# A change to a kernel

A Trainium2 kernel in Tile. Each change is traced through the code before it is run; then its result is given, and at the end why.

## The inputs

From the reference program:

~~~python
D_MODEL = 1024
BATCH = 1
SEQ = 512
DEPTH = 1
MEM_LEN = 256
MOBA_HEADS = 8
MOBA_HEAD_DIM = 64
MOBA_BLOCK = 256
MOBA_TOPK = 3
FOX_HEADS = 8
FOX_HEAD_DIM = 64
MEM_HEADS = 4
MEM_HEAD_DIM = 128
Q_BLOCK = 128
ROPE_THETA = 500000.0
ROPE_FRACTION_DIV = 4
N_BRANCHES = 3
D_FF = ((-((-8 * D_MODEL) // 3)) + 255) // 256 * 256
NORM_EPS = 1e-6
MOBA_WIDTH = MOBA_HEADS * MOBA_HEAD_DIM
FOX_WIDTH = FOX_HEADS * FOX_HEAD_DIM
MEM_WIDTH = MEM_HEADS * MEM_HEAD_DIM
IN_SIZES = (MOBA_WIDTH,) * 3 + (FOX_WIDTH,) * 3 + (FOX_HEADS, MEM_WIDTH) + (D_MODEL,) * N_BRANCHES
D_IN = sum(IN_SIZES)
kernel_name = "hybrid_moba_fox_memory_layer"
_drawn_inputs = setup_inputs
def setup_inputs(seed: int = 0) -> dict:
    key = jax.random.key(seed)
    ks = jax.random.split(key, 24)
    L = DEPTH
    def normal(k, shape, scale):
        return jax.random.normal(k, shape, jnp.float32) * scale
    def gain(k, shape):
        return 1.0 + 0.1 * jax.random.normal(k, shape, jnp.float32)
    return {
        "x": normal(ks[0], (BATCH, SEQ, D_MODEL), 1.0),
        "mem": normal(ks[1], (BATCH, MEM_LEN, D_MODEL), 1.0),
        "g_mix": gain(ks[2], (L, D_MODEL)),
        "w_in": normal(ks[3], (L, D_MODEL, D_IN), D_MODEL ** -0.5),
        "b_forget": 4.0 + 0.5 * jax.random.normal(ks[4], (L, FOX_HEADS), jnp.float32),
        "g_q_moba": gain(ks[5], (L, MOBA_HEAD_DIM)),
        "g_k_moba": gain(ks[6], (L, MOBA_HEAD_DIM)),
        "g_q_fox": gain(ks[7], (L, FOX_HEAD_DIM)),
        "g_k_fox": gain(ks[8], (L, FOX_HEAD_DIM)),
        "g_q_mem": gain(ks[9], (L, MEM_HEAD_DIM)),
        "g_k_mem": gain(ks[10], (L, MEM_HEAD_DIM)),
        "g_mem": gain(ks[11], (L, D_MODEL)),
        "w_mem_kv": normal(ks[12], (L, D_MODEL, 2 * MEM_WIDTH), D_MODEL ** -0.5),
        "w_br_moba": normal(ks[13], (L, MOBA_WIDTH, D_MODEL), MOBA_WIDTH ** -0.5),
        "w_br_fox": normal(ks[14], (L, FOX_WIDTH, D_MODEL), FOX_WIDTH ** -0.5),
        "w_br_mem": normal(ks[15], (L, MEM_WIDTH, D_MODEL), MEM_WIDTH ** -0.5),
        "w_out": normal(ks[16], (L, D_MODEL, D_MODEL), D_MODEL ** -0.5),
        "g_ffn": gain(ks[17], (L, D_MODEL)),
        "w_gate": normal(ks[18], (L, D_MODEL, D_FF), D_MODEL ** -0.5),
        "w_up": normal(ks[19], (L, D_MODEL, D_FF), D_MODEL ** -0.5),
        "w_down": normal(ks[20], (L, D_FF, D_MODEL), D_FF ** -0.5),
    }
def setup_inputs(seed=0):
    import zlib
    import numpy as np
    out = dict(_drawn_inputs(seed))
    spreads = {}
    factors = {'g_q_moba': 5.983,
     'g_k_moba': 5.891,
     'g_q_fox': 4.584,
     'g_k_fox': 4.977,
     'g_q_mem': 8.0,
     'g_k_mem': 8.0,
     'g_mem': 6.234}
    for name, (base, spread) in spreads.items():
        noise = np.random.default_rng([zlib.crc32(name.encode()), seed]).standard_normal(out[name].shape)
        drawn = base * np.exp(spread * noise) if base else spread * noise
        out[name] = jnp.asarray(drawn.astype(out[name].dtype))
    for name, factor in factors.items():
        out[name] = (out[name] * factor).astype(out[name].dtype)
    return out
~~~

## The kernel

This version passes the check below.

~~~python
from collections import deque
from contextlib import ExitStack
import numpy as np
import concourse.bass as bass
import concourse.tile as tile
from concourse import mybir
from concourse._compat import with_exitstack
from concourse.masks import make_identity
F32 = mybir.dt.float32
F32R = mybir.dt.float32r
AF = mybir.ActivationFunctionType
OP = mybir.AluOpType
AX = mybir.AxisListType
P = 128
S = 512
NT = S // P
M = 256
MT = M // P
D = 1024
KD = D // P
DFF = 2816
KF = DFF // P
EPS = 1e-6
BIG = 1e30
SLOT = 1056
NSLOT = 47
Q_M, K_M, V_M, Q_F, K_F, V_F, Q_C, A_M, A_F, A_C = (
    0, 512, 1024, 1536, 2048, 2560, 3080, 3592, 4616, 5640)
PASSES = ((0, 0), (0, 1), (1, 0))
def f32(ap):
    return ap.bitcast(F32)
@with_exitstack
def hybrid_layer(ctx, tc, rope, x, mem, g_mix, w_in, b_forget, g_q_moba, g_k_moba, g_q_fox,
                 g_k_fox, g_q_mem, g_k_mem, g_mem, w_mem_kv, w_br_moba, w_br_fox, w_br_mem,
                 w_out, g_ffn, w_gate, w_up, w_down, out):
    nc = tc.nc
    act, dve, pool, pe = nc.scalar, nc.vector, nc.gpsimd, nc.tensor
    consts = ctx.enter_context(tc.tile_pool(name="consts", bufs=1))
    U = ctx.enter_context(tc.tile_pool(name="u", bufs=1))
    small = ctx.enter_context(tc.tile_pool(name="small", bufs=6))
    psum = ctx.enter_context(tc.tile_pool(name="psum", bufs=1, space=bass.MemoryType.PSUM))
    dram = ctx.enter_context(tc.tile_pool(name="dram", bufs=1, space=bass.MemoryType.DRAM))
    ctx.enter_context(tc.manual_schedule())
    def slot(name, dt=F32):
        return U.tile([P, SLOT], dt, name=name, tag="u", bufs=NSLOT)
    table = [None]
    def use_table(name):
        if table[0] != name:
            act.preload_act_table_set(name)
            table[0] = name
    halves = {}
    def half_slot(name):
        t = halves.pop(name, None)
        if t is not None:
            return t[:, 512:1024]
        halves[name] = t = slot(name)
        return t[:, :512]
    BANKS = {"m": 3, "a": 5}
    def bank(tag):
        return psum.tile([P, 512], F32, name="ps_" + tag, tag=tag, bufs=BANKS[tag])
    def sm(name, w, bufs=6):
        return small.tile([P, w], F32, name=name, tag=name, bufs=bufs)
    def dsrc(t, offset, pattern):
        return bass.AP(tensor=t.tensor, offset=t.offset + offset, ap=pattern)
    pieces = []
    def plan_cols(w, rows, ncols, col, width):
        for k in range(0, rows // P, 4):
            pieces.append((dsrc(w, k * P * ncols + col, [[ncols, P], [P * ncols, 4], [1, width]]),
                           4, width))
    DIN = w_in.shape[2]
    for c in (0, 256):
        plan_cols(w_mem_kv, D, 1024, c, 256)
    for c in (512, 768):
        plan_cols(w_mem_kv, D, 1024, c, 256)
    for c in (0, 256):
        plan_cols(w_in, D, DIN, Q_C + c, 256)
    def plan_gates(a, wb, chunks):
        for c in chunks:
            plan_cols(w_in, D, DIN, a + 256 * c, 256)
            plan_cols(wb, 512, D, 256 * c, 256)
    for b in (Q_M, K_M, V_M):
        plan_cols(w_in, D, DIN, b, 256)
    plan_gates(A_C, w_br_mem, (0, 1))
    for b in (Q_M, K_M, V_M):
        plan_cols(w_in, D, DIN, b + 256, 256)
    plan_gates(A_C, w_br_mem, (2, 3))
    plan_cols(w_in, D, DIN, V_F + 256, 264)
    plan_cols(w_in, D, DIN, Q_F + 256, 256)
    plan_cols(w_in, D, DIN, K_F + 256, 256)
    plan_gates(A_M, w_br_moba, (0, 1))
    for b in (Q_F, K_F, V_F):
        plan_cols(w_in, D, DIN, b, 256)
    plan_gates(A_M, w_br_moba, (2, 3))
    plan_gates(A_F, w_br_fox, (0, 1, 2, 3))
    for c in range(0, D, 256):
        plan_cols(w_out, D, D, c, 256)
    for c in range(0, DFF, 256):
        plan_cols(w_gate, D, DFF, c, 256)
        plan_cols(w_up, D, DFF, c, 256)
    for k in range(KF):
        pieces.append((dsrc(w_down, k * P * D, [[D, P], [1, D]]), 1, D))
    raws, split = {}, {}
    st = {"load": 0, "split": 0, "take": 0}
    RAW_AHEAD = 3
    def load_next():
        i = st["load"]
        if i >= len(pieces):
            return
        src, nk, w = pieces[i]
        r = slot("w_raw")
        dst = r[:, :nk * w] if nk == 1 else r[:, :nk * w].rearrange("p (k c) -> p k c", k=nk)
        nc.sync.dma_start(dst, src)
        raws[i] = r
        st["load"] += 1
    def split_next():
        i = st["split"]
        if i >= len(pieces):
            return
        _, nk, w = pieces[i]
        n = nk * w
        if i not in split:
            split[i] = slot("w_hi", F32R), slot("w_lo", F32R)
            c = slice(0, n // 2)
        else:
            c = slice(n // 2, n)
        r, (hi, lo) = raws[i], split[i]
        act.activation(hi[:, c], r[:, c], AF.Copy)
        pend.append(lambda: dve.tensor_tensor(lo[:, c], r[:, c], f32(hi[:, c]), op=OP.subtract))
        if c.start:
            run_pend()
            raws.pop(i)
            split[i] = tuple(t[:, :n].rearrange("p (k c) -> p k c", k=nk) for t in (hi, lo))
            st["split"] += 1
            load_next()
    def take(n):
        while st["split"] < st["take"] + n:
            split_next()
        run_pend()
        got = [split.pop(st["take"] + j) for j in range(n)]
        st["take"] += n
        return got
    side = deque()
    deferred = []
    pace = {"credit": 0.0, "ns": 0, "n": 0}
    QUANTUM = 1300
    AHEAD = 2
    pend = []
    def run_pend():
        for fn in pend:
            fn()
        pend.clear()
    def run_due():
        due = [d for d in deferred if d[0] <= 1]
        deferred[:] = [[d[0] - 1, d[1]] for d in deferred if d[0] > 1]
        for d in due:
            d[1]()
    def tick():
        if st["split"] < st["take"] + AHEAD:
            split_next()
        run_due()
        if side:
            pace["credit"] += side[0][0]
            while pace["credit"] >= 1 and side:
                pace["credit"] -= 1
                side.popleft()[1]()
        if not side:
            pace["credit"] = 0.0
        run_pend()
    def mm(ps, lhsT, rhs, n, start, stop):
        if pace["ns"] >= QUANTUM:
            pace["ns"] = 0
            tick()
        pe.matmul(ps, lhsT, rhs, start=start, stop=stop)
        pace["ns"] += n * 0.42
    def flush_side():
        while side:
            side.popleft()[1]()
            run_due()
            run_pend()
        for _ in range(2):
            run_due()
            run_pend()
    def beside(steps, rate):
        side.extend((rate, fn) for fn in steps)
    def later(n, fn):
        deferred.append([n, fn])
    def evac_split(hi, lo, src, scale=None, late=False):
        if scale is None:
            act.activation(hi, src, AF.Copy)
            def low():
                dve.tensor_tensor(lo, src, f32(hi), op=OP.subtract)
        else:
            act.activation(hi, src, AF.Copy, scale=scale)
            def low():
                dve.scalar_tensor_tensor(lo, src, scale, f32(hi), op0=OP.mult, op1=OP.subtract)
        if late:
            pend.append(low)
        else:
            low()
    def rsqrt(ss, inv_n, w, delay=0):
        v, y0, a, r = sm("rv", 16), sm("ry", 16), sm("ra", 16), sm("rr", 16)
        v, y0, a, r = v[:, :w], y0[:, :w], a[:, :w], r[:, :w]
        def estimate():
            dve.tensor_scalar(v, ss, inv_n, EPS, op0=OP.mult, op1=OP.add)
            use_table("natural_log_exp_and_others")
            act.activation(a, v, AF.Ln)
            act.activation(y0, a, AF.Exp, scale=-0.5)
        def newton():
            dve.tensor_tensor(a, y0, y0, op=OP.mult)
            dve.scalar_tensor_tensor(a, a, -0.5, v, op0=OP.mult, op1=OP.mult)
            dve.scalar_tensor_tensor(r, a, 1.5, y0, op0=OP.add, op1=OP.mult)
        if delay:
            later(delay, estimate)
            later(delay + 1, newton)
        else:
            estimate()
            newton()
        return r
    use_table("natural_log_exp_and_others")
    grow_mem = consts.tile([8, P], F32, name="grow_mem")
    nc.scalar.dma_start(grow_mem, g_mem.rearrange("o (k p) -> (o k) p", p=P))
    mem_h, x_t = [], []
    def load_mem(half):
        r = slot("mem_h")
        v = r[:, :1024].rearrange("p (t d) -> p t d", t=MT)
        nc.sync.dma_start(v, mem[0, :, half * 512:(half + 1) * 512].rearrange("(t p) d -> p t d", p=P))
        mem_h.append(v)
    def load_x():
        r = slot("x_t")
        t = len(x_t)
        nc.sync.dma_start(r[:, :D], x[0, t * P:(t + 1) * P, :])
        x_t.append(r)
    load_mem(0)
    load_next()
    load_mem(1)
    for _ in range(3):
        load_next()
    load_x()
    ident = consts.tile([P, P], F32, name="ident")
    make_identity(nc, ident)
    NG = 22
    GMIX, GFFN, GQF, GQM, GQC, GKF, GKM, GKC = 0, 8, 16, 17, 18, 19, 20, 21
    grow = consts.tile([NG, P], F32, name="grow")
    nc.sync.dma_start(grow[0:8], g_mix.rearrange("o (k p) -> (o k) p", p=P))
    nc.sync.dma_start(grow[8:16], g_ffn.rearrange("o (k p) -> (o k) p", p=P))
    for r, g in ((GQF, g_q_fox), (GQM, g_q_moba), (GKF, g_k_fox), (GKM, g_k_moba)):
        nc.sync.dma_start(grow[r:r + 1].rearrange("o (a d) -> o a d", a=2),
                            dsrc(g, 0, [[64, 1], [0, 2], [1, 64]]))
    nc.sync.dma_start(grow[GQC:GQC + 1], g_q_mem)
    nc.sync.dma_start(grow[GKC:GKC + 1], g_k_mem)
    load_x()
    rope_t = consts.tile([P, NT, 32], F32, name="rope_t")
    nc.gpsimd.dma_start(rope_t, rope)
    grot = consts.tile([P, 2, 16], F32, name="grot")
    nc.gpsimd.dma_start(grot[:, 0], dsrc(g_q_moba, 0, [[0, P], [1, 16]]))
    nc.gpsimd.dma_start(grot[:, 1], dsrc(g_k_moba, 0, [[0, P], [1, 16]]))
    bfor = consts.tile([P, 8], F32, name="bfor")
    nc.gpsimd.dma_start(bfor, dsrc(b_forget, 0, [[0, P], [1, 8]]))
    mz = consts.tile([P, 512], F32, name="mz")
    pool.memset(mz, 0.0)
    pool.affine_select(mz[:, 384:512], mz[:, 384:512], pattern=[[-1, P]], compare_op=OP.is_ge,
                       fill=BIG, base=0, channel_multiplier=1)
    gcol_mem = consts.tile([P, 8], F32, name="gcol_mem")
    gcol = consts.tile([P, NG], F32, name="gcol")
    cg = consts.tile([P, 2, NT, 16], F32, name="cg")
    sg = consts.tile([P, 2, NT, 16], F32, name="sg")
    tp = bank("a")
    pe.transpose(tp[:, :8], grow_mem, ident[:8, :8])
    dve.tensor_copy(gcol_mem, tp[:, :8])
    mhT = []
    def turn_mem(half):
        banks = [bank("a"), bank("a")]
        mslots = [slot("mhT", F32R) for _ in range(2)]
        for b in range(2):
            for kk in range(2):
                for t in range(MT):
                    k = 2 * b + kk
                    pe.transpose(banks[b][:, kk * 256 + t * P:kk * 256 + (t + 1) * P],
                                 mem_h[half][:, t, k * P:(k + 1) * P], ident)
        for kk in range(2):
            for b in range(2):
                k = 4 * half + 2 * b + kk
                hi, lo = (mslots[b][:, kk * 512 + o:kk * 512 + o + 256] for o in (0, 256))
                evac_split(hi, lo, banks[b][:, kk * 256:(kk + 1) * 256], gcol_mem[:, k:k + 1])
        for b in range(2):
            for kk in range(2):
                mhT.append(tuple(mslots[b][:, kk * 512 + o:kk * 512 + o + 256] for o in (0, 256)))
    def mem_rms():
        ssp, ssm = sm("ssp", 4, 1), sm("ssm", 2, 1)
        for t in range(MT):
            for half in range(2):
                sq = half_slot("sqm")
                act.activation(sq, mem_h[half][:, t, :], AF.Square,
                               accum_out=ssp[:, 2 * t + half:2 * t + half + 1])
        dve.tensor_reduce(ssm, ssp.rearrange("p (t a) -> p t a", a=2), axis=AX.X, op=OP.add)
        return rsqrt(ssm, 1.0 / D, 2)
    def small_gains():
        tg = bank("a")
        pe.transpose(tg[:, :NG], grow, ident[:NG, :NG])
        dve.tensor_copy(gcol, tg[:, :NG])
        for a in (0, 64):
            dve.memset(gcol[a:a + 16, GQM:GQM + 1], 1.0)
            dve.memset(gcol[a:a + 16, GKM:GKM + 1], 1.0)
        dve.tensor_scalar(gcol[:, GQF:GQM + 1], gcol[:, GQF:GQM + 1], -(64.0 ** -0.5), None, op0=OP.mult)
        dve.tensor_scalar(gcol[:, GQC:GQC + 1], gcol[:, GQC:GQC + 1], -(128.0 ** -0.5), None, op0=OP.mult)
        for j in range(2):
            g = grot[:, j:j + 1, :].to_broadcast([P, NT, 16])
            pool.tensor_tensor(cg[:, j], rope_t[:, :, 0:16], g, op=OP.mult)
            for a in (0, 8):
                g8 = grot[:, j:j + 1, 8 - a:16 - a].to_broadcast([P, NT, 8])
                pool.tensor_tensor(sg[:, j, :, a:a + 8], rope_t[:, :, 16 + a:24 + a], g8, op=OP.mult)
    def tok_group(lhs, t, W, n, tag="m"):
        ps = bank(tag)
        nk = len(lhs)
        for k in range(nk):
            for a, b in PASSES:
                mm(ps[:, :n], lhs[k][a][:, t * P:(t + 1) * P], W[k // 4][b][:, k % 4, :n], n,
                   (k == 0 and (a, b) == PASSES[0]), (k == nk - 1 and (a, b) == PASSES[-1]))
        return ps
    def mem_groups(first=False):
        ps = [bank("m"), bank("m")]
        for half in range(2):
            W = take(1)[0]
            for t in range(MT):
                for k in range(4 * half, 4 * half + 4):
                    for a, b in PASSES:
                        mm(ps[t][:, :256], mhT[k][a][:, t * P:(t + 1) * P], W[b][:, k % 4, :], 256,
                           (k == 0 and (a, b) == PASSES[0]), (k == KD - 1 and (a, b) == PASSES[-1]))
                if first and half == 0 and t == 0:
                    turn_mem(1)
        return ps
    def head_chunk(lhs, ntok, d, kind, gc, dst, blk0, scale=None, lag=8, pre=None):
        if lhs is not None:
            W = take(2)
        nh = 256 // d
        raw = slot("raw")
        ss = sm("ss", 16, 4)
        for t in range(ntok):
            ps = tok_group(lhs, t, W, 256) if lhs is not None else pre[t]
            r = raw[:, t * 256:(t + 1) * 256]
            if scale is None:
                act.activation(r, ps[:, :256], AF.Copy)
            else:
                act.activation(r, ps[:, :256], AF.Copy, scale=scale[:, t:t + 1])
            sq = small.tile([P, 256], F32, name="sq", tag="sq", bufs=2)
            act.activation(sq, r, AF.Square)
            pend.append(lambda t=t, sq=sq: dve.tensor_reduce(
                ss[:, t * nh:(t + 1) * nh], sq.rearrange("p (h d) -> p h d", h=nh),
                axis=AX.X, op=OP.add))
            if t == ntok - 1:
                w = ntok * nh
                rs = rsqrt(ss[:, :w], 1.0 / d, w, 2)
                def norm(t0, t1):
                    n = (t1 - t0) * nh
                    r3 = raw[:, t0 * 256:t1 * 256].rearrange("p (g d) -> p g d", d=d)
                    pool.tensor_tensor(r3, r3, rs[:, t0 * nh:t1 * nh, None].to_broadcast([P, n, d]),
                                       op=OP.mult)
                def rotate():
                    j = 0 if gc == GQM else 1
                    r4 = raw[:, :ntok * 256].rearrange("p (t h d) -> p t h d", t=ntok, h=nh)
                    tmp = small.tile([P, ntok, nh, 16], F32, name="rtmp", tag="rtmp", bufs=2)
                    for a in (0, 8):
                        pool.tensor_tensor(
                            tmp[:, :, :, a:a + 8], r4[:, :, :, 8 - a:16 - a],
                            sg[:, j, :, None, a:a + 8].to_broadcast([P, ntok, nh, 8]), op=OP.mult)
                    pool.tensor_tensor(r4[:, :, :, :16], r4[:, :, :, :16],
                                       cg[:, j, :, None, :].to_broadcast([P, ntok, nh, 16]), op=OP.mult)
                    pool.tensor_tensor(r4[:, :, :, :16], r4[:, :, :, :16], tmp, op=OP.add)
                later(4, lambda: norm(0, 2))
                if ntok == NT:
                    later(5, lambda: norm(2, 4))
                if kind == "rope":
                    later(6, rotate)
                def turn_pair(blk):
                    tb = bank("a")
                    for tt in range(ntok):
                        pe.transpose(tb[:, tt * P:(tt + 1) * P],
                                     raw[:, tt * 256 + blk * P:tt * 256 + (blk + 1) * P], ident)
                    g = gcol[:, gc:gc + 1]
                    if gc in (GQM, GQF):
                        o = slot("qT", F32R)
                        dst[blk0 + blk] = o
                        o2 = [(o[:, 0:512], o[:, 0:512]), (o[:, 512:1024], o[:, 512:1024])]
                    else:
                        ks = [slot("kT", F32R), slot("kT", F32R)]
                        dst[blk0 + blk] = ks
                        o2 = [(k[:, 0:512], k[:, 512:1024]) for k in ks]
                    for h, (hi, lo) in enumerate(o2):
                        r = slice(64 * h, 64 * h + 64)
                        act.activation(hi[r], tb[r], AF.Copy, scale=g[r])
                    for h, (hi, lo) in enumerate(o2):
                        r = slice(64 * h, 64 * h + 64)
                        q = slice(64 - 64 * h, 128 - 64 * h)
                        dve.scalar_tensor_tensor(lo[q if gc in (GQM, GQF) else r], tb[r], g[r],
                                                 f32(hi[r]), op0=OP.mult, op1=OP.subtract)
                    if gc not in (GQM, GQF):
                        def double():
                            nc.gpsimd.dma_start(ks[0][64:128, :1024], ks[0][0:64, :1024])
                            nc.gpsimd.dma_start(ks[1][0:64, :1024], ks[1][64:128, :1024])
                        later(1, double)
                def turn(blk):
                    if d == 64:
                        return turn_pair(blk)
                    tb = bank("a")
                    w = ntok * P
                    for tt in range(ntok):
                        pe.transpose(tb[:, tt * P:(tt + 1) * P],
                                     raw[:, tt * 256 + blk * P:tt * 256 + (blk + 1) * P], ident)
                    o = slot("qkT", F32R)
                    evac_split(o[:, :w], o[:, w:2 * w], tb[:, :w], gcol[:, gc:gc + 1])
                    dst[blk0 + blk] = (o[:, :w], o[:, w:2 * w])
                later(lag, lambda: turn(0))
                later(lag + 1, lambda: turn(1))
    QC, KC, VC = {}, {}, {}
    QM, KM, VM = {}, {}, {}
    QF, KF_, VF = {}, {}, {}
    hT = []
    def prep_x(t):
        ssx = sm("ssx", 1, 4)
        junk = slot("junk")
        act.activation(junk[:, :D], x_t[t][:, :D], AF.Square, accum_out=ssx)
        r = rsqrt(ssx, 1.0 / D, 1)
        pool.tensor_scalar(x_t[t][:, :D], x_t[t][:, :D], r, 1.0, op0=OP.mult, op1=OP.mult)
    def turn_x(k):
        tb = bank("a")
        for t in range(NT):
            pe.transpose(tb[:, t * P:(t + 1) * P], x_t[t][:, k * P:(k + 1) * P], ident)
        o = slot("hT", F32R)
        evac_split(o[:, :512], o[:, 512:1024], tb, gcol[:, GMIX + k:GMIX + k + 1])
        hT.append((o[:, :512], o[:, 512:1024]))
    def idle():
        pass
    beside([idle] * 4 + [lambda: prep_x(0), lambda: prep_x(1), small_gains, idle, idle,
                         lambda: prep_x(2), lambda: prep_x(3), idle]
           + [lambda k=k: turn_x(k) for k in range(KD)], 1.0)
    turn_mem(0)
    for c in range(2):
        pre = mem_groups(c == 0)
        if c == 0:
            load_x()
            load_x()
            rs_mem = mem_rms()
        head_chunk(None, MT, 128, "plain", GKC, KC, 2 * c, scale=rs_mem, lag=6, pre=pre)
    vslots = [slot("memv", F32R) for _ in range(MT)]
    for c in range(2):
        pre = mem_groups()
        for t in range(MT):
            ps = pre[t]
            hi, lo = (vslots[t][:, o + c * 256:o + (c + 1) * 256] for o in (0, 512))
            evac_split(hi, lo, ps[:, :256], rs_mem[:, t:t + 1])
    flush_side()
    for c in range(2):
        head_chunk(hT, NT, 128, "plain", GQC, QC, 2 * c)
    YC, YM, YF = {}, {}, {}
    def mem_attention():
        state = {}
        def scores(h, u):
            ps = bank("a")
            for i2 in range(2):
                i = 2 * u + i2
                for a, b in PASSES:
                    pe.matmul(ps[:, i2 * 256:(i2 + 1) * 256], QC[h][a][:, i * P:(i + 1) * P],
                              KC[h][b], start=(a, b) == PASSES[0], stop=(a, b) == PASSES[-1])
            state["s", h, u] = ps
        def softmax(h, u):
            ps = state.pop(("s", h, u))
            pt = half_slot("p_t")
            mn, sume, rc = sm("mn", 2), sm("se", 2), sm("rc", 2)
            dve.tensor_reduce(mn, ps.rearrange("p (a b) -> p a b", a=2), axis=AX.X, op=OP.min)
            state["p", h, u] = pt, ps, mn, sume, rc
        def exps(h, u):
            pt, ps, mn, sume, rc = state["p", h, u]
            for i2 in range(2):
                act.activation(pt[:, i2 * 256:(i2 + 1) * 256], ps[:, i2 * 256:(i2 + 1) * 256], AF.Exp,
                               scale=-1.0, bias=mn[:, i2:i2 + 1], accum_out=sume[:, i2:i2 + 1])
            def scale():
                dve.reciprocal(rc, sume)
                for i2 in range(2):
                    c = slice(i2 * 256, (i2 + 1) * 256)
                    pool.tensor_scalar(pt[:, c], pt[:, c], rc[:, i2:i2 + 1], 1.0, op0=OP.mult,
                                       op1=OP.mult)
            later(1, scale)
        def turn(h, u):
            if u == 0:
                state["t", h] = slot("memph", F32R), slot("mempl", F32R)
            pt = state.pop(("p", h, u))[0]
            tb = bank("a")
            for j in range(2):
                for i2 in range(2):
                    pe.transpose(tb[:, j * 256 + i2 * P:j * 256 + (i2 + 1) * P],
                                 pt[:, i2 * 256 + j * P:i2 * 256 + (j + 1) * P], ident)
            hi, lo = (t[:, :1024].rearrange("p (j q) -> p j q", j=2)[:, :, u * 256:(u + 1) * 256]
                      for t in state["t", h])
            evac_split(hi, lo, tb.rearrange("p (j q) -> p j q", j=2), late=True)
        def values(h):
            PT = state.pop(("t", h))
            yb = bank("a")
            for j in range(2):
                for a, b in PASSES:
                    pe.matmul(yb, vslots[j][:, a * 512 + h * P:a * 512 + (h + 1) * P],
                              PT[b][:, j * 512:(j + 1) * 512],
                              start=(j == 0 and (a, b) == PASSES[0]),
                              stop=(j == 1 and (a, b) == PASSES[-1]))
            o = slot("yT", F32R)
            evac_split(o[:, :512], o[:, 512:1024], yb, late=True)
            YC[h] = (o[:, :512], o[:, 512:1024])
        units = [(h, u) for h in range(4) for u in range(2)]
        steps = []
        for n in range(len(units) + 4):
            def step(n=n):
                if n < len(units):
                    scores(*units[n])
                    softmax(*units[n])
                if 0 <= n - 4 < len(units) and units[n - 4][1] == 1:
                    values(units[n - 4][0])
                if 0 <= n - 2 < len(units):
                    turn(*units[n - 2])
                if n < len(units):
                    exps(*units[n])
            steps.append(step)
        return steps
    def attention(pairs, Q, K, V, Y, bias):
        state = {}
        def scores(p, s, i):
            nk = (i + 1) * P
            n = max(256, nk)
            ps = bank("a")
            for b in range(2):
                pe.matmul(ps[:, :n], Q[p][:, s * 512 + i * P:s * 512 + (i + 1) * P],
                          K[p][s][:, b * 512:b * 512 + n], start=b == 0, stop=b == 1)
            state["s", p, s, i] = ps
        def softmax(p, s, i):
            nk = (i + 1) * P
            ps = state.pop(("s", p, s, i))
            pt = half_slot("p_t")
            mn, sume, rc = sm("mn", 2), sm("se", 2), sm("rc", 2)
            mn, sume, rc = mn[:, :1], sume[:, :1], rc[:, :1]
            if bias is None:
                dve.tensor_tensor_reduce(pt[:, :nk], ps[:, :nk], mz[:, 384 - i * P:512], op0=OP.add,
                                         op1=OP.min, scale=1.0, scalar=3e38, accum_out=mn)
            else:
                cb = bias[2 * p + s]
                first = 3e38
                if i:
                    m0 = sm("m0", 1)
                    dve.tensor_tensor_reduce(pt[:, :i * P], ps[:, :i * P], cb[:, :i * P], op0=OP.add,
                                             op1=OP.min, scale=1.0, scalar=3e38, accum_out=m0)
                    first = m0
                dve.tensor_tensor_reduce(pt[:, i * P:nk], ps[:, i * P:nk],
                                         cb[:, 512 + i * P:512 + nk], op0=OP.add, op1=OP.min,
                                         scale=1.0, scalar=first, accum_out=mn)
            state["p", p, s, i] = pt, mn, sume, rc
        def exps(p, s, i):
            nk = (i + 1) * P
            pt, mn, sume, rc = state["p", p, s, i]
            act.activation(pt[:, :nk], pt[:, :nk], AF.Exp, scale=-1.0, bias=mn, accum_out=sume)
            def scale():
                dve.reciprocal(rc, sume)
                pool.tensor_scalar(pt[:, :nk], pt[:, :nk], rc, 1.0, op0=OP.mult, op1=OP.mult)
            later(1, scale)
        def turn(p, s, i):
            half = i // 2
            if i % 2 == 0:
                if half == 0:
                    t = slot("pt0", F32R)[:, :1024].rearrange("p (a j q) -> p a j q", a=2, j=2)
                    state["t", p, s, half] = t[:, 0], t[:, 1]
                else:
                    state["t", p, s, half] = tuple(
                        slot("pt1", F32R)[:, :1024].rearrange("p (j q) -> p j q", j=4)
                        for _ in range(2))
                for t in state["t", p, s, half]:
                    pool.memset(f32(t[:, i + 1, 0:P]), 0.0)
            pt = state.pop(("p", p, s, i))[0]
            tb = bank("a")
            for j in range(i + 1):
                pe.transpose(tb[:, j * P:(j + 1) * P], pt[:, j * P:(j + 1) * P], ident)
            o = (i % 2) * P
            hi, lo = (t[:, :i + 1, o:o + P] for t in state["t", p, s, half])
            evac_split(hi, lo, tb[:, :(i + 1) * P].rearrange("p (j q) -> p j q", q=P), late=True)
        def values(p, s, half):
            PT = state.pop(("t", p, s, half))
            nj = 2 * half + 2
            yb = bank("a")
            for j in range(nj):
                for b in range(2):
                    pe.matmul(yb[:, :256], V[p][:, j, 2 * s:2 * s + 2, :], PT[b][:, j, :],
                              start=(j == 0 and b == 0), stop=(j == nj - 1 and b == 1))
            if (s, half) == (0, 0):
                state["y", p] = half_slot("y32")
            y32 = state["y", p]
            own, oth = slice(64 * s, 64 * s + 64), slice(64 - 64 * s, 128 - 64 * s)
            c = slice(half * 256, half * 256 + 256)
            act.activation(y32[own, c], yb[oth, :256], AF.Copy)
            pend.append(lambda: dve.tensor_tensor(y32[own, c], yb[own, :256], y32[own, c], op=OP.add))
            if (s, half) == (1, 1):
                def finish():
                    o = slot("yT", F32R)
                    evac_split(o[:, :512], o[:, 512:1024], y32, late=True)
                    Y[p] = (o[:, :512], o[:, 512:1024])
                later(1, finish)
                state.pop(("y", p))
        units = [(p, s, 2 * half + e) for p in pairs for half in range(2) for s in range(2)
                 for e in range(2)]
        LAG = 4
        steps = []
        for n in range(len(units) + LAG + 2):
            def step(n=n):
                if n < len(units):
                    scores(*units[n])
                    softmax(*units[n])
                m = n - LAG - 2
                if 0 <= m < len(units) and units[m][2] % 2 == 1:
                    p, s, i = units[m]
                    values(p, s, i // 2)
                m += 2
                if 0 <= m < len(units):
                    turn(*units[m])
                if n < len(units):
                    exps(*units[n])
            steps.append(step)
        return steps
    def v_chunk(V, pairs, n=256, extra=None):
        W = take(2)
        for p in pairs:
            V[p] = slot("v", F32R)[:, :1024].rearrange("p (j s d) -> p j s d", j=4, s=4)
        for t in range(NT):
            ps = tok_group(hT, t, W, n)
            for a, p in enumerate(pairs):
                src = ps[:, a * P:(a + 1) * P].rearrange("p (s d) -> p s d", s=2)
                evac_split(V[p][:, t, 0:4:3, :], V[p][:, t, 1:3, :], src, late=True)
            if extra is not None:
                extra(t, ps)
    acc, mg = {}, {}
    def feat_group(W, f, rhs, ps, c0=0, n=512):
        nk = len(rhs)
        for k in range(nk):
            for a, b in PASSES:
                mm(ps[:, c0:c0 + n], W[k // 4][a][:, k % 4, f * P:(f + 1) * P],
                   rhs[k][b][:, c0:c0 + n], n,
                   (k == 0 and (a, b) == PASSES[0]), (k == nk - 1 and (a, b) == PASSES[-1]))
    def gate_chunk(bi, Y, jc):
        if bi == 0:
            acc[jc] = slot("acc")
        W = take(2)
        th = slot("th")
        for f in range(2):
            ps = bank("m")
            feat_group(W, f, hT, ps)
            use_table("exp_and_others")
            act.activation(th[:, f * 512:(f + 1) * 512], ps, AF.Tanh, scale=0.5)
        W = take(1)
        if any(p not in Y for p in range(4)):
            flush_side()
        rhs = [Y[p] for p in range(4)]
        for f in range(2):
            ps = bank("m")
            feat_group(W, f, rhs, ps)
            t = th[:, f * 512:(f + 1) * 512]
            a = acc[jc][:, f * 512:(f + 1) * 512]
            if bi == 0:
                dve.scalar_tensor_tensor(a, t, 1.0, ps, op0=OP.add, op1=OP.mult)
                continue
            dve.scalar_tensor_tensor(t, t, 1.0, ps, op0=OP.add, op1=OP.mult)
            if bi == 1:
                pool.tensor_tensor(a, a, t, op=OP.add)
                continue
            dve.tensor_tensor(a, a, t, op=OP.add)
            o = slot("mg", F32R)
            hi, lo = o[:, :512], o[:, 512:1024]
            act.activation(hi, a, AF.Copy, scale=0.5)
            dve.scalar_tensor_tensor(lo, a, 0.5, f32(hi), op0=OP.mult, op1=OP.subtract)
            mg[2 * jc + f] = (hi, lo)
    head_chunk(hT, NT, 64, "rope", GQM, QM, 0)
    beside(mem_attention(), 0.75)
    head_chunk(hT, NT, 64, "rope", GKM, KM, 0)
    v_chunk(VM, (0, 1))
    later(2, lambda: beside(attention((0, 1), QM, KM, VM, YM, None), 0.5))
    for jc in (0, 1):
        gate_chunk(0, YC, jc)
    head_chunk(hT, NT, 64, "rope", GQM, QM, 2)
    head_chunk(hT, NT, 64, "rope", GKM, KM, 2)
    v_chunk(VM, (2, 3))
    later(2, lambda: beside(attention((2, 3), QM, KM, VM, YM, None), 0.5))
    for jc in (2, 3):
        gate_chunk(0, YC, jc)
    z = consts.tile([P, NT, 8], F32, name="z")
    bias = {}
    def forget(t, ps):
        dve.tensor_tensor(z[:, t, :], ps[:, 256:264], bfor, op=OP.add)
        if t == NT - 1:
            w = NT * 8
            zf = z.rearrange("p t h -> p (t h)")
            a, e, s, q, r = (small.tile([P, w], F32, name="lf" + str(j), tag="lf" + str(j), bufs=1)
                             for j in range(5))
            def f1():
                act.activation(a, zf, AF.Abs)
                act.activation(e, a, AF.Exp, scale=-1.0)
            def f2():
                dve.tensor_scalar(a, e, 2.0, None, op0=OP.add)
                dve.reciprocal(s, a)
                dve.tensor_tensor(s, s, e, op=OP.mult)
                dve.tensor_tensor(q, s, s, op=OP.mult)
                dve.tensor_scalar(r, q, 1.0 / 17, 1.0 / 15, op0=OP.mult, op1=OP.add)
            def f3(ns):
                for n in ns:
                    dve.tensor_tensor(r, r, q, op=OP.mult)
                    dve.tensor_scalar(r, r, 1.0 / n, None, op0=OP.add)
            def f4():
                dve.scalar_tensor_tensor(r, r, 2.0, s, op0=OP.mult, op1=OP.mult)
                dve.scalar_tensor_tensor(r, zf, 0.0, r, op0=OP.min, op1=OP.subtract)
            def cum():
                tb = bank("a")
                for tt in range(NT):
                    pe.transpose(tb[:8, tt * P:(tt + 1) * P], r[:, tt * 8:(tt + 1) * 8], ident)
                c = slot("cum")
                dve.memset(c[:8, 512:1024], 0.0)
                dve.tensor_tensor_scan(c[:8, 0:512], tb[:8, :], c[:8, 512:1024], initial=0.0,
                                       op0=OP.add, op1=OP.add)
                cd = dram.tile([8, 512], F32, name="cum_d")
                nc.scalar.dma_start(cd, c[:8, 0:512])
                state_c.append(cd)
            later(1, f1)
            later(2, f2)
            for j, n in enumerate((13, 11, 9, 7, 5, 3, 1)):
                later(3 + j, lambda n=n: f3((n,)))
            later(10, f4)
            later(12, cum)
    state_c = []
    def load_bias(h):
        b = bias[h] = slot("ckb")
        nc.scalar.dma_start(b[:, :512], state_c[0][h:h + 1, :].to_broadcast([P, 512]))
    def mask_bias(h):
        b = bias[h]
        pool.tensor_tensor(b[:, 512:1024].rearrange("p (a k) -> p a k", a=4),
                           b[:, :512].rearrange("p (a k) -> p a k", a=4),
                           mz[:, None, 384:512].to_broadcast([P, 4, P]), op=OP.add)
    v_chunk(VF, (2, 3), 264, forget)
    head_chunk(hT, NT, 64, "plain", GQF, QF, 2)
    head_chunk(hT, NT, 64, "plain", GKF, KF_, 2)
    for h in (4, 5, 6, 7):
        load_bias(h)
    for h in (4, 5, 6, 7):
        later(h, lambda h=h: mask_bias(h))
    later(10, lambda: beside(attention((2, 3), QF, KF_, VF, YF, bias), 0.65))
    for jc in (0, 1):
        gate_chunk(1, YM, jc)
    head_chunk(hT, NT, 64, "plain", GQF, QF, 0)
    head_chunk(hT, NT, 64, "plain", GKF, KF_, 0)
    for h in (0, 1, 2, 3):
        load_bias(h)
    v_chunk(VF, (0, 1))
    for h in (0, 1, 2, 3):
        later(h + 1, lambda h=h: mask_bias(h))
    later(2, lambda: beside(attention((0, 1), QF, KF_, VF, YF, bias), 0.85))
    for jc in (2, 3):
        gate_chunk(1, YM, jc)
    for jc in range(4):
        gate_chunk(2, YF, jc)
    use_table("natural_log_exp_and_others")
    mgl = [mg[j] for j in range(KD)]
    x1 = []
    for t in range(NT):
        r = slot("x1")
        nc.sync.dma_start(r[:, :D], x[0, t * P:(t + 1) * P, :])
        x1.append(r)
    ss2 = consts.tile([P, NT, 4], F32, name="ss2")
    def out_group(t, c, W):
        ps = tok_group(mgl, t, W, 256)
        xs = x1[t][:, c * 256:(c + 1) * 256]
        dve.tensor_tensor(xs, ps[:, :256], xs, op=OP.add)
        sq = small.tile([P, 256], F32, name="sq", tag="sq", bufs=2)
        act.activation(sq, xs, AF.Square, accum_out=ss2[:, t, c:c + 1])
    for c in range(2):
        W = take(2)
        for t in range(NT):
            out_group(t, c, W)
    W2, W3 = take(2), take(2)
    h2 = {}
    h2T = []
    def norm2(t):
        s1 = sm("s1", 1, 4)
        dve.tensor_reduce(s1, ss2[:, t, :], axis=AX.X, op=OP.add)
        r = rsqrt(s1, 1.0 / D, 1)
        h2[t] = slot("h2")
        dve.tensor_scalar(h2[t][:, :D], x1[t][:, :D], r, None, op0=OP.mult)
    def turn2(u):
        for b4, tag in enumerate("aaaa"):
            tb = bank(tag)
            for k2 in range(2):
                k = 2 * b4 + k2
                for t2 in range(2):
                    o = k2 * 256 + t2 * P
                    pe.transpose(tb[:, o:o + P], h2[2 * u + t2][:, k * P:(k + 1) * P], ident)
            for k2 in range(2):
                k = 2 * b4 + k2
                if u == 0:
                    o = slot("h2T", F32R)
                    h2T.append((o[:, :512], o[:, 512:1024]))
                hi, lo = (a[:, u * 256:(u + 1) * 256] for a in h2T[k])
                evac_split(hi, lo, tb[:, k2 * 256:(k2 + 1) * 256], gcol[:, GFFN + k:GFFN + k + 1])
    for t in range(NT):
        out_group(t, 2, W2)
        out_group(t, 3, W3)
        norm2(t)
        if t == 2:
            turn2(0)
    use_table("silu_and_others")
    gT = []
    def glu(sl, ps_g):
        act.activation(sl, ps_g, AF.Silu)
    def glu_end(sl, ps_u):
        dve.tensor_tensor(sl, sl, ps_u, op=OP.mult)
        o = slot("gT", F32R)
        evac_split(o[:, :512], o[:, 512:1024], sl)
        gT.append((o[:, :512], o[:, 512:1024]))
    Wg, Wu = take(2), take(2)
    ps4 = [bank("m"), bank("m"), bank("m"), bank("a")]
    for half in range(2):
        for n, (W, f) in enumerate(((Wg, 0), (Wg, 1), (Wu, 0), (Wu, 1))):
            feat_group(W, f, h2T, ps4[n], half * 256, 256)
            if half == 0 and n == 1:
                turn2(1)
    sl = slot("silu")
    for f in range(2):
        glu(sl[:, f * 512:(f + 1) * 512], ps4[f])
    for f in range(2):
        glu_end(sl[:, f * 512:(f + 1) * 512], ps4[2 + f])
    for c in range(1, DFF // 256):
        Wg = take(2)
        sl = slot("silu")
        for f in range(2):
            ps = bank("m")
            feat_group(Wg, f, h2T, ps)
            glu(sl[:, f * 512:(f + 1) * 512], ps)
        Wu = take(2)
        for f in range(2):
            ps = bank("m")
            feat_group(Wu, f, h2T, ps)
            glu_end(sl[:, f * 512:(f + 1) * 512], ps)
    accs = [bank(tag) for tag in "aaaaammm"]
    TAIL = 6
    def down(t, n, k, W):
        ps = accs[2 * t + n]
        for a, b in PASSES:
            mm(ps, gT[k][a][:, t * P:(t + 1) * P], W[b][:, 0, n * 512:(n + 1) * 512], 512,
               (k == 0 and (a, b) == PASSES[0]), (k == KF - 1 and (a, b) == PASSES[-1]))
    for k in range(KF - TAIL):
        W = take(1)[0]
        for t in range(NT):
            for n in range(2):
                down(t, n, k, W)
    Ws = take(TAIL)
    for t in range(NT):
        for n in range(2):
            for j in range(TAIL):
                down(t, n, KF - TAIL + j, Ws[j])
            o = slot("o")
            dve.tensor_tensor(o[:, :512], accs[2 * t + n], x1[t][:, n * 512:(n + 1) * 512], op=OP.add)
            nc.sync.dma_start(out[0, t * P:(t + 1) * P, n * 512:(n + 1) * 512], o[:, :512])
def rope_table():
    half, rot = 8, 16
    inv = (np.float32(1.0) / (np.float32(500000.0) ** (
        np.arange(half, dtype=np.float32) * np.float32(2.0) / np.float32(rot)))).astype(np.float32)
    ang = np.arange(S, dtype=np.float32)[:, None] * inv[None, :]
    cos, sin = np.cos(ang), np.sin(ang)
    t = np.concatenate([cos, cos, -sin, sin], axis=1).astype(np.float32)
    return np.ascontiguousarray(t.reshape(NT, P, 32).transpose(1, 0, 2))
_INS = ['x', 'mem', 'g_mix', 'w_in', 'b_forget', 'g_q_moba', 'g_k_moba', 'g_q_fox', 'g_k_fox',
        'g_q_mem', 'g_k_mem', 'g_mem', 'w_mem_kv', 'w_br_moba', 'w_br_fox', 'w_br_mem', 'w_out',
        'g_ffn', 'w_gate', 'w_up', 'w_down']
_OUTS = [((1, 512, 1024), 'float32')]
def kernel(**inputs):
    import concourse.bacc as _bacc
    from concourse.bass_utils import run_bass_kernel_spmd as _run
    nc = _bacc.Bacc("TRN2", target_bir_lowering=False, num_devices=1)
    arrays, args = {}, []
    rope = rope_table()
    arrays["const_rope"] = rope
    args.append(nc.dram_tensor("const_rope", rope.shape, F32, kind="ExternalInput").ap())
    for name in _INS:
        a = np.ascontiguousarray(inputs[name])
        arrays[f"in_{name}_dram"] = a
        args.append(nc.dram_tensor(f"in_{name}_dram", a.shape, mybir.dt.from_np(a.dtype),
                                   kind="ExternalInput").ap())
    for i, (shape, dtype) in enumerate(_OUTS):
        dt = mybir.dt.from_np(np.dtype(dtype))
        args.append(nc.dram_tensor(f"out_{i}_dram", shape, dt, kind="ExternalOutput").ap())
    with tile.TileContext(nc) as tc:
        hybrid_layer(tc, *args)
    r = _run(nc, [arrays], core_ids=[0])
    return r.results[0]["out_0_dram"]
~~~

## The check

Each version is built for the chip and then run in the instruction-level simulator with its race detector on. The run must end, and the outputs must be finite and agree with the reference within bounds. A version can fail by a data race, a semaphore race, a deadlock, NaN or inf, wrong values, a read of memory that it has not written, or a refusal by the build. The simulator fills memory that was never written with NaN and refuses most reads of bytes that still belong to an earlier tile. Tile gives a tile its slot at its first write; tiles of one tag take their slots in the order in which the code first writes them, while other ready work may be reordered; a deadlock over slots is found when the kernel is built.

## Change 1, to the kernel above

~~~diff
--- before.py
+++ after.py
@@ -197,10 +197,16 @@
             pend.append(low)
         else:
             low()
-    def rsqrt(ss, inv_n, w, delay=0):
+    def rsqrt(ss, inv_n, w, delay=0, rows=None, nh=1):
         v, y0, a, r = sm("rv", 16), sm("ry", 16), sm("ra", 16), sm("rr", 16)
         v, y0, a, r = v[:, :w], y0[:, :w], a[:, :w], r[:, :w]
+        def by_rows(o, i):
+            o3, i3 = (q.rearrange("p (t h) -> p t h", h=nh) for q in (o, i))
+            dve.tensor_tensor(o3, i3, rows[:, :, None].to_broadcast([P, w // nh, nh]), op=OP.mult)
         def estimate():
+            if rows is not None:
+                by_rows(ss, ss)
+                by_rows(ss, ss)
             dve.tensor_scalar(v, ss, inv_n, EPS, op0=OP.mult, op1=OP.add)
             use_table("natural_log_exp_and_others")
             act.activation(a, v, AF.Ln)
@@ -209,6 +215,8 @@
             dve.tensor_tensor(a, y0, y0, op=OP.mult)
             dve.scalar_tensor_tensor(a, a, -0.5, v, op0=OP.mult, op1=OP.mult)
             dve.scalar_tensor_tensor(r, a, 1.5, y0, op0=OP.add, op1=OP.mult)
+            if rows is not None:
+                by_rows(r, r)
         if delay:
             later(delay, estimate)
             later(delay + 1, newton)
@@ -285,15 +293,10 @@
         for b in range(2):
             for kk in range(2):
                 mhT.append(tuple(mslots[b][:, kk * 512 + o:kk * 512 + o + 256] for o in (0, 256)))
-    def mem_rms():
-        ssp, ssm = sm("ssp", 4, 1), sm("ssm", 2, 1)
-        for t in range(MT):
-            for half in range(2):
-                sq = half_slot("sqm")
-                act.activation(sq, mem_h[half][:, t, :], AF.Square,
-                               accum_out=ssp[:, 2 * t + half:2 * t + half + 1])
-        dve.tensor_reduce(ssm, ssp.rearrange("p (t a) -> p t a", a=2), axis=AX.X, op=OP.add)
-        return rsqrt(ssm, 1.0 / D, 2)
+    ssp, ssm = sm("ssp", 4, 1), sm("ssm", 2, 1)
+    def mem_square(t, half):
+        act.activation(half_slot("sqm"), mem_h[half][:, t, :], AF.Square,
+                       accum_out=ssp[:, 2 * t + half:2 * t + half + 1])
     def small_gains():
         tg = bank("a")
         pe.transpose(tg[:, :NG], grow, ident[:NG, :NG])
@@ -317,7 +320,7 @@
                 mm(ps[:, :n], lhs[k][a][:, t * P:(t + 1) * P], W[k // 4][b][:, k % 4, :n], n,
                    (k == 0 and (a, b) == PASSES[0]), (k == nk - 1 and (a, b) == PASSES[-1]))
         return ps
-    def mem_groups(first=False):
+    def mem_groups():
         ps = [bank("m"), bank("m")]
         for half in range(2):
             W = take(1)[0]
@@ -326,10 +329,8 @@
                     for a, b in PASSES:
                         mm(ps[t][:, :256], mhT[k][a][:, t * P:(t + 1) * P], W[b][:, k % 4, :], 256,
                            (k == 0 and (a, b) == PASSES[0]), (k == KD - 1 and (a, b) == PASSES[-1]))
-                if first and half == 0 and t == 0:
-                    turn_mem(1)
         return ps
-    def head_chunk(lhs, ntok, d, kind, gc, dst, blk0, scale=None, lag=8, pre=None):
+    def head_chunk(lhs, ntok, d, kind, gc, dst, blk0, lag=8, pre=None, rows=None):
         if lhs is not None:
             W = take(2)
         nh = 256 // d
@@ -338,10 +339,7 @@
         for t in range(ntok):
             ps = tok_group(lhs, t, W, 256) if lhs is not None else pre[t]
             r = raw[:, t * 256:(t + 1) * 256]
-            if scale is None:
-                act.activation(r, ps[:, :256], AF.Copy)
-            else:
-                act.activation(r, ps[:, :256], AF.Copy, scale=scale[:, t:t + 1])
+            act.activation(r, ps[:, :256], AF.Copy)
             sq = small.tile([P, 256], F32, name="sq", tag="sq", bufs=2)
             act.activation(sq, r, AF.Square)
             pend.append(lambda t=t, sq=sq: dve.tensor_reduce(
@@ -349,7 +347,8 @@
                 axis=AX.X, op=OP.add))
             if t == ntok - 1:
                 w = ntok * nh
-                rs = rsqrt(ss[:, :w], 1.0 / d, w, 2)
+                e = 2 if rows is None else 4
+                rs = rsqrt(ss[:, :w], 1.0 / d, w, e, rows=rows, nh=nh)
                 def norm(t0, t1):
                     n = (t1 - t0) * nh
                     r3 = raw[:, t0 * 256:t1 * 256].rearrange("p (g d) -> p g d", d=d)
@@ -366,11 +365,11 @@
                     pool.tensor_tensor(r4[:, :, :, :16], r4[:, :, :, :16],
                                        cg[:, j, :, None, :].to_broadcast([P, ntok, nh, 16]), op=OP.mult)
                     pool.tensor_tensor(r4[:, :, :, :16], r4[:, :, :, :16], tmp, op=OP.add)
-                later(4, lambda: norm(0, 2))
+                later(e + 2, lambda: norm(0, 2))
                 if ntok == NT:
-                    later(5, lambda: norm(2, 4))
+                    later(e + 3, lambda: norm(2, 4))
                 if kind == "rope":
-                    later(6, rotate)
+                    later(e + 4, rotate)
                 def turn_pair(blk):
                     tb = bank("a")
                     for tt in range(ntok):
@@ -415,12 +414,17 @@
     QM, KM, VM = {}, {}, {}
     QF, KF_, VF = {}, {}, {}
     hT = []
-    def prep_x(t):
-        ssx = sm("ssx", 1, 4)
-        junk = slot("junk")
-        act.activation(junk[:, :D], x_t[t][:, :D], AF.Square, accum_out=ssx)
-        r = rsqrt(ssx, 1.0 / D, 1)
+    ssx = sm("ssx", NT, 1)
+    def square_x(t):
+        act.activation(slot("junk")[:, :D], x_t[t][:, :D], AF.Square, accum_out=ssx[:, t:t + 1])
+    def scale_x(t):
+        r = rsx[t // 2][:, t % 2:t % 2 + 1]
         pool.tensor_scalar(x_t[t][:, :D], x_t[t][:, :D], r, 1.0, op0=OP.mult, op1=OP.mult)
+    rsx = {}
+    def rms_x(half):
+        rsx[half] = rsqrt(ssx[:, 2 * half:2 * half + 2], 1.0 / D, 2, 1)
+        later(3, lambda: scale_x(2 * half))
+        later(3, lambda: scale_x(2 * half + 1))
     def turn_x(k):
         tb = bank("a")
         for t in range(NT):
@@ -430,17 +434,26 @@
         hT.append((o[:, :512], o[:, 512:1024]))
     def idle():
         pass
-    beside([idle] * 4 + [lambda: prep_x(0), lambda: prep_x(1), small_gains, idle, idle,
-                         lambda: prep_x(2), lambda: prep_x(3), idle]
+    rs_mem = sm("rsm", MT, 1)
+    def rms_mem():
+        dve.tensor_reduce(ssm, ssp.rearrange("p (t a) -> p t a", a=2), axis=AX.X, op=OP.add)
+        r = rsqrt(ssm, 1.0 / D, 2)
+        dve.tensor_copy(rs_mem, r)
+    beside([lambda: mem_square(0, 0), lambda: mem_square(1, 0), lambda: mem_square(0, 1),
+            lambda: mem_square(1, 1), rms_mem, lambda: square_x(0), lambda: square_x(1),
+            lambda: rms_x(0), small_gains, lambda: square_x(2), lambda: square_x(3),
+            lambda: rms_x(1), idle, idle, idle]
            + [lambda k=k: turn_x(k) for k in range(KD)], 1.0)
+    split_next()
+    split_next()
     turn_mem(0)
+    turn_mem(1)
     for c in range(2):
-        pre = mem_groups(c == 0)
+        pre = mem_groups()
         if c == 0:
             load_x()
             load_x()
-            rs_mem = mem_rms()
-        head_chunk(None, MT, 128, "plain", GKC, KC, 2 * c, scale=rs_mem, lag=6, pre=pre)
+        head_chunk(None, MT, 128, "plain", GKC, KC, 2 * c, lag=8, pre=pre, rows=rs_mem)
     vslots = [slot("memv", F32R) for _ in range(MT)]
     for c in range(2):
         pre = mem_groups()
~~~

### Trace

1. Hunks, in order.
 - `rsqrt`: adds `rows`, `nh` and `by_rows`, which multiplies `ss` twice and `r` once on DVE (tags `rv ry ra rr`).
 - `mem_rms` becomes `mem_square(t, half)`, with `ssp` [P,4] and `ssm` [P,2] made outside.
 - `mem_groups`: loses `first` and the `turn_mem(1)` inside it.
 - `head_chunk`: loses `scale`, gains `rows`. The raw copy is unscaled, and the delay `e` is 2 or 4.
 - `prep_x`: split into `square_x`, `rms_x` and `scale_x`, with one `ssx` [P,4], bufs 1.
 - Side list: now 15 entries plus 8 `turn_x`. New `rs_mem` = tag `rsm` [P,2], written by `rms_mem`.
 - Two early `split_next()` calls; both `turn_mem` calls come up front; K chunks use `lag=8, rows=rs_mem`.

2. Does `rms_mem` copy `r` before it is written? The call is `rsqrt(ssm, 1.0 / D, 2)`. The third parameter is `w`, so w=2 and delay=0. The `else` branch runs `estimate()` and `newton()` at once, so `dve.tensor_copy(rs_mem, r)` follows the write of `r`, [P,2] to [P,2]. By contrast `rsqrt(ssx[...], 1.0 / D, 2, 1)` has delay 1: estimate at 1, newton at 2, and the `later(3, ...)` scaling comes after both.

3. Tick positions. `mm` adds 256*0.42 = 107.52. Twelve calls give 1290.24 and thirteen give 1397.8, so a tick precedes mm 14, 27, 40, 53 and so on. One `mem_groups` is 2*2*4*3 = 48 mm and four are 192. Ticks fall at 14+13j, the fourteenth at 183. Three ticks precede the end of group 1, seven precede mm 96. At rate 1.0 each tick pops one side step, after `run_due()`.

4. Is `rs_mem` written before its first reader? The squares run in ticks 1 to 4 and `rms_mem` in tick 5. The first K chunk is called after tick 3. Its `later(4, estimate)` counts 4,3,2,1 over ticks 4 to 7 and fires in tick 7. `by_rows` therefore reads `rs_mem` two ticks after its write. Newton is tick 8, `norm` (6) tick 9, `turn(0)` (8) tick 11, `turn(1)` tick 12. The V evacuations that use `rs_mem[:, t:t+1]` come after mm 144. The ordering closes.

5. Are the `ss` sums emitted before that estimate? The reduces sit in `pend`, and the next `take(1)` calls `run_pend()` before any tick. Two `sq` tiles are open with bufs 2 (ntok=2), so neither waits for a third.

6. `gcol` for the K turns: `small_gains` is side entry 9, tick 9. `turn(0)` reads `gcol[:, gc:gc + 1]` in tick 11. With the old lag of 6 it would have been tick 9 before the side step; `lag=8` avoids that.

7. Second K chunk, called after tick 7: estimate tick 11, newton 12, norm 13, turns at run_due 15 and 16. These are the first two iterations of `flush_side`, which runs a step and then `run_due()`. They are done before the attention that uses KC.

8. x path. `square_x(0)`, `square_x(1)` are ticks 6 and 7. `rms_x(0)` is tick 8: estimate 9, newton 10, scale 11. `square_x(2)`, `square_x(3)` are ticks 10 and 11. `rms_x(1)` is tick 12: estimate 13, newton 14, scale at run_due 15. Does `turn_x(0)`, entry 16, come ahead of that scale? Fourteen entries pop in the ticks. Flush iteration 1 pops entry 15 (`idle`) and then runs run_due 15, which emits `scale_x(2)` and `scale_x(3)`. Iteration 2 pops `turn_x(0)`. One iteration of margin closes it. `x_t[2]` and `x_t[3]` are loaded after group 1, before tick 10. The columns of `ssx` read in tick 9 are 0 and 1, both written.

9. Arithmetic. With unscaled u and row factor q, the wanted value is q*u*rsqrt(q²Σu²/d + EPS). `by_rows(ss, ss)` twice gives q²Σu², and `by_rows(r, r)` multiplies the result by q. Shapes: w=4, nh=2, "p (t h)" gives [P,2,2], and `rows[:, :, None]` broadcast is [P,2,2]. The column order `t * nh` plus head matches t outer. `norm` multiplies `raw` by it. Inputs and output are fp32 SBUF on DVE, starting at partition 0 like their neighbours, so the two-quadrant hazard in the Trainium skill's "VectorE: DVE Perf Modes" does not arise. That page also says DRAIN does not protect a same-engine read after write, so the in-place chain needs waits. Tile traces these accesses and emits them; none goes round a tile.

10. Early splits. `raws[0]` exists after four `load_next()` calls. The first `split_next` makes hi/lo and pends the first half. The second has `c.start` nonzero, so it runs both pends, pops the raw and loads piece 4. Each closure holds its own `c`. `take(1)` then finds split=1 and pops piece 0.

11. Order of `mhT`: `turn_mem(0)` appends k=0..3 and `turn_mem(1)` k=4..7, both before any reader. They use four "a" banks of five, each evacuated in its own call. `mem_groups` still uses two "m" banks of three, one accumulation group per bank with `start` only at k=0. Moving the transposes out of the open groups leaves those groups intact.

12. Slots. Early live tiles: mem_h 2, x_t 4, mhT 4, raws about 4, splits up to about 6, raw 2, KC 4, memv 2, hT 8, plus junk and `sqm`: under 40 of 47. `mem_h` is held to tick 4 only. `half_slot("sqm")` is called four times, two whole pairs. After the flush, do the early splits shift later peaks? `AHEAD` caps splits at take+2, a cap that the seven or so ticks of a 96-mm chunk reach anyway, and mm counts and tick phase are unchanged. No new peak appears.

13. Small tiles. `rr` has 6 buffers; between ticks 5 and 15 at most two are open, each read by the next one or two ticks. `rs_mem` has a tag of its own, so the long-lived value no longer occupies an `rr` buffer. `ssx` goes from 4 bufs of [P,1] to one [P,4], and `rsm` adds 8 bytes (32 if padded, against 96 saved), so space does not grow beyond bytes. The formed total, 198528 for slots plus about 5592 constants plus about 6760 small, is near 210900 bytes of about 208 KiB. Checked in bytes with 32-byte padding: old `ssx` 128, new `ssx` 32 plus `rsm` 32, a net decrease of 64. Unpadded the change is +8 against roughly 1900 left.

14. Remaining callers: `mem_groups()` has no argument left over, no `head_chunk` call passes `scale`, and calls with `rows=None` get e=2 and delays 4, 5, 6 as before.

15. Weighing. No fault was met. The riskiest new access is the read of `rs_mem` in the first chunk's `estimate`, closed by `e = 2 if rows is None else 4` against `rms_mem` in tick 5. The next is `turn_x(0)` after `scale_x(3)`, closed by the third `idle` and the order within `flush_side`. A slot wait over an unseen allocator detail is the remaining doubt. The forecast is that the version passes.

Verdict before the run: it passes the check (chance of passing: 90 in 100).

### Result

The version passed the check.

## Why change 1 passed

A near version read memory that it had not written, or went out of bounds:

~~~text
RuntimeError: Attempt to read data for sbuf tensor rsm_126 (id: 28) accessed memory that's uninitialized
~~~

From that version to this one:

~~~diff
--- before.py
+++ after.py
@@ -348,5 +348,6 @@
             if t == ntok - 1:
                 w = ntok * nh
-                rs = rsqrt(ss[:, :w], 1.0 / d, w, 2, rows=rows, nh=nh)
+                e = 2 if rows is None else 4
+                rs = rsqrt(ss[:, :w], 1.0 / d, w, e, rows=rows, nh=nh)
                 def norm(t0, t1):
                     n = (t1 - t0) * nh
@@ -365,9 +366,9 @@
                                        cg[:, j, :, None, :].to_broadcast([P, ntok, nh, 16]), op=OP.mult)
                     pool.tensor_tensor(r4[:, :, :, :16], r4[:, :, :, :16], tmp, op=OP.add)
-                later(4, lambda: norm(0, 2))
+                later(e + 2, lambda: norm(0, 2))
                 if ntok == NT:
-                    later(5, lambda: norm(2, 4))
+                    later(e + 3, lambda: norm(2, 4))
                 if kind == "rope":
-                    later(6, rotate)
+                    later(e + 4, rotate)
                 def turn_pair(blk):
                     tb = bank("a")
~~~

The easiest place to break was the first K chunk's read of `rs_mem`. By the code, `tick()` calls `run_due()` before it pops a side step, and `rms_mem` is the fifth side step at rate 1.0, so it runs late in tick 5. The first `head_chunk` is called after tick 3. `later(n, ...)` fires in the n-th `run_due()`.

In the near version `rsqrt` got delay 2, so `estimate` ran in tick 5's `run_due()`. Its `by_rows(ss, ss)` read `rs_mem` just before the same tick popped `rms_mem`, whose `dve.tensor_copy(rs_mem, r)` is the tile's only write. The message names `rsm_126`, the tile of tag `rsm`, as uninitialized; it does not name the reading instruction, which is likely that `by_rows`.

`e = 2 if rows is None else 4` moves `estimate` to tick 7, two ticks after the write, and newton to tick 8. The lines `later(e + 2, lambda: norm(0, 2))` and its two neighbours then move as well. Without them `norm` would be emitted in tick 7, before newton writes `rs` in tick 8. `lag=8` puts `turn(0)` in tick 11, after `norm` in tick 9 and `small_gains` in tick 9.

The deciding rule comes from code and message: Tile orders conflicting accesses to a tile as they are emitted, so a read emitted before the only write finds nothing written.

The trace in hindsight. The forecast was right. Step 4 decided it: `rms_mem` in tick 5, `estimate` in tick 7. Step 3's count holds: twelve calls give 1290.24, thirteen 1397.76, so three ticks precede the end of group 1. Steps 6 to 8 also recount correctly, including `scale_x(3)` in the fifteenth `run_due()` ahead of `turn_x(0)` in the second flush iteration.



Step 4 did not work out delay 2, the case that the near version ran. The slot count of step 12 was partly an estimate; the pass settles the doubt about a slot wait in the build and the simulator, not the chip's behaviour.

To carry over. When a value moves from an immediate computation into a paced side step, count the tick of its write and of each deferred reader, and within one tick check whether due work is emitted before the side step. When one delay is raised, raise the delays of its consumers with it.
